# A change to a kernel

A Trainium2 kernel in Tile. Each change is traced through the code before it is run; then its result is given, and at the end why.

## The inputs

From the reference program:

~~~python
D_MODEL = 1024
BATCH = 1
SEQ = 512
DEPTH = 2
HEAD_DIM = 64
MIX_WIDTH = D_MODEL
ATT_Q_HEADS = (MIX_WIDTH // 2) // HEAD_DIM
ATT_KV_HEADS = 2
ATT_GROUP = ATT_Q_HEADS // ATT_KV_HEADS
ATT_WIDTH = ATT_Q_HEADS * HEAD_DIM
ATT_KV_WIDTH = ATT_KV_HEADS * HEAD_DIM
WINDOW = 128
BLOCK = 128
RWKV_HEADS = (MIX_WIDTH // 4) // HEAD_DIM
RWKV_WIDTH = RWKV_HEADS * HEAD_DIM
DECAY_LORA = 64
ICLR_LORA = 64
GATE_LORA = 128
RWKV_GN_EPS = 64e-5
CONV_WIDTH = MIX_WIDTH - ATT_WIDTH - RWKV_WIDTH
CONV_K = 3
ATT_PROJ_WIDTH = ATT_WIDTH + 2 * ATT_KV_WIDTH
RWKV_SIZES = (RWKV_WIDTH, RWKV_WIDTH, RWKV_WIDTH, DECAY_LORA, ICLR_LORA, GATE_LORA)
RWKV_PROJ_WIDTH = 3 * RWKV_WIDTH + DECAY_LORA + ICLR_LORA + GATE_LORA
CONV_PROJ_WIDTH = 3 * CONV_WIDTH
PROJ_WIDTH = ATT_PROJ_WIDTH + RWKV_PROJ_WIDTH + CONV_PROJ_WIDTH
D_FF = 2816
N_MOD = 9
EPS = 1e-6
kernel_name = "hymba_style_hybrid_swa_rwkv7_shortconv_macaron_adaln"
_drawn_inputs = setup_inputs
def setup_inputs(seed: int = 0) -> dict:
    key = jax.random.key(seed)
    ks = iter(jax.random.split(key, 32))
    nrm = lambda shape, s: jax.random.normal(next(ks), shape, jnp.float32) * s
    L, D = DEPTH, D_MODEL
    return {
        'x': nrm((BATCH, SEQ, D), 1.0),
        'c': nrm((BATCH, D), 1.0),
        'w_ada': nrm((L, D, N_MOD * D), 0.1 * D ** -0.5),
        'b_ada': nrm((L, N_MOD * D), 0.01),
        'g_ffn1': 1.0 + nrm((L, D), 0.05),
        'w_ffn1_in': nrm((L, D, 2 * D_FF), D ** -0.5),
        'w_ffn1_out': nrm((L, D_FF, D), D_FF ** -0.5),
        'g_mix': 1.0 + nrm((L, D), 0.05),
        'w_mix_in': nrm((L, D, PROJ_WIDTH), D ** -0.5),
        'w_mix_out': nrm((L, MIX_WIDTH, D), MIX_WIDTH ** -0.5),
        'att_q_gain': 1.0 + nrm((L, HEAD_DIM), 0.05),
        'att_k_gain': 1.0 + nrm((L, HEAD_DIM), 0.05),
        'att_sinks': nrm((L, ATT_Q_HEADS), 1.0),
        'rwkv_mu': jax.random.uniform(next(ks), (L, RWKV_PROJ_WIDTH), jnp.float32),
        'rwkv_w0': jax.random.uniform(next(ks), (L, RWKV_WIDTH), jnp.float32, -6.0, -1.0),
        'rwkv_w_w2': nrm((L, DECAY_LORA, RWKV_WIDTH), 0.1 * DECAY_LORA ** -0.5),
        'rwkv_a0': nrm((L, RWKV_WIDTH), 0.1),
        'rwkv_a_w2': nrm((L, ICLR_LORA, RWKV_WIDTH), 0.1 * ICLR_LORA ** -0.5),
        'rwkv_g_w2': nrm((L, GATE_LORA, RWKV_WIDTH), GATE_LORA ** -0.5),
        'rwkv_k_k': 1.0 + nrm((L, RWKV_WIDTH), 0.1),
        'rwkv_k_a': 1.0 + nrm((L, RWKV_WIDTH), 0.1),
        'rwkv_r_k': nrm((L, RWKV_HEADS, HEAD_DIM), 0.1),
        'rwkv_gn_w': 1.0 + nrm((L, RWKV_WIDTH), 0.05),
        'rwkv_gn_b': nrm((L, RWKV_WIDTH), 0.01),
        'conv_w': nrm((L, CONV_K, CONV_WIDTH), CONV_K ** -0.5),
        'g_ffn2': 1.0 + nrm((L, D), 0.05),
        'w_ffn2_in': nrm((L, D, 2 * D_FF), D ** -0.5),
        'w_ffn2_out': nrm((L, D_FF, D), D_FF ** -0.5),
    }
def setup_inputs(seed=0):
    import zlib
    import numpy as np
    out = dict(_drawn_inputs(seed))
    spreads = {}
    factors = {'att_q_gain': 6.777,
     'att_k_gain': 7.327,
     'att_sinks': 12.419,
     'rwkv_w_w2': 8.0,
     'rwkv_a0': 3.526,
     'rwkv_a_w2': 3.645,
     'rwkv_gn_w': 3.338,
     'rwkv_gn_b': 8.0}
    for name, (base, spread) in spreads.items():
        noise = np.random.default_rng([zlib.crc32(name.encode()), seed]).standard_normal(out[name].shape)
        drawn = base * np.exp(spread * noise) if base else spread * noise
        out[name] = __import__('jax').numpy.asarray(drawn.astype(out[name].dtype))
    for name, factor in factors.items():
        out[name] = (out[name] * factor).astype(out[name].dtype)
    return out
~~~

## The kernel

This version passes the check below. Parts that the changes do not touch are left out, as marked.

~~~python
import math
from contextlib import ExitStack, contextmanager, nullcontext
import concourse.bass as bass
import concourse.tile as tile
from concourse import mybir
from concourse._compat import with_exitstack
F32 = mybir.dt.float32
F32R = mybir.dt.float32r
I32 = mybir.dt.int32
AF = mybir.ActivationFunctionType
ALU = mybir.AluOpType
AXL = mybir.AxisListType
ORDER = mybir.DependencyInfo(mybir.DependencyClass.Sync, mybir.DependencyReason.DATA)
P = 128
D = 1024
T = 512
L = 2
KD = D // P
FF = 2816
NF = FF // P
EPS = 1e-6
GN_EPS = 64e-5
NB = T // P
CH = 64
NC = T // CH
HB = math.exp(-0.5) / 2
BASE = 16
QE = False
TILES = ("key", "value", "q0", "q1", "q2", "q3", "lo", "k0", "r0", "v0", "c0", "u0", "o0", "k1", "r1", "v1", "gate", "c1", "u1", "o1")
STEPS = ("c0","w1","S00","x0","w1","C00","x1","c1","w1",4,"q0","q1",4,"q2","q3","D01","x2","x3","T0",4,"q4","q5","D02","x4","x5",4,"q6","q7",2,"T1",2,"u","D03","v","x6","x7","D11",2,"r","S10",1,"a0","a1","C10",1,"n0","n1","a2","l0","a3","l1","n2","n3",2,"S12","a4","l2","a5","l3",2,"C12","S13","n4","n5","a6","l4","a7","l5",2,"C13","n6","n7",1,"l6","l7",1)
PAD = 26
# ... lines 32 to 42 stand in the diff
    cols, n = {}, 0
    for name, w in spec:
        cols[name] = (n, n + w)
        n += w
    return cols, n
PAR, NPAR = _columns((
    ("b_ada", 72), ("g1", 8), ("gm", 8), ("g2", 8), ("qg", 1), ("kg", 1), ("sinks", 8),
    ("mu", 8), ("w0", 2), ("a0", 2), ("kk", 2), ("ka", 2), ("rk", 2), ("gnw", 2), ("gnb", 2),
    ("cw", 6),
))
CON, NCON = _columns((
    ("ident", P), ("bones", P), ("su", CH), ("iu", CH), ("diag", CH),
    ("lev0", CH), ("lev1", CH), ("i64", CH), ("mc", P), ("mp", P), ("mq", P),
))
@with_exitstack
def trunk_kernel(ctx, tc, ins, out, layers=L, phases=("ffn1", "mix", "ffn2")):
    nc = tc.nc
    PSUM = bass.MemoryType.PSUM
    const = ctx.enter_context(tc.tile_pool(name="const", bufs=1))
    small_ = ctx.enter_context(tc.tile_pool(name="small", bufs=2))
    hp_ = ctx.enter_context(tc.tile_pool(name="hres", bufs=1))
    wp = ctx.enter_context(tc.tile_pool(name="wp", bufs=3))
    hn0 = ctx.enter_context(tc.tile_pool(name="hn0", bufs=2))
    hnp = ctx.enter_context(tc.tile_pool(name="hnp", bufs=2 * KD - 2))
    hnp.tile([P, GAP // 4], F32, name="gap", tag="gap", bufs=1)
    sp = ctx.enter_context(tc.tile_pool(name="sp", bufs=2))
    ps = ctx.enter_context(tc.tile_pool(name="ps", bufs=4, space=PSUM))
    dram = ctx.enter_context(tc.tile_pool(name="dram", bufs=1, space=bass.MemoryType.DRAM))
    tt, stt, ts = nc.vector.tensor_tensor, nc.vector.scalar_tensor_tensor, nc.vector.tensor_scalar
    act, mm = nc.scalar.activation, nc.tensor.matmul
    def E(name="e", dt=F32):
        return sp.tile([P, T], dt, name=name, tag="e", bufs=4)
    BANKS = ("mm", "r0", "r1", "x")
    turn = [0]
    def psum(shape, name, tag="x"):
        return ps.tile(shape, F32, name=name, tag=tag, bufs=2)
    def psmm(tags=("mm",)):
        turn[0] += 1
        return psum([P, T], "ps_mm", tags[turn[0] % len(tags)])
    def mm3(acc, w, k, x, sl, start, stop):
        wH, wL, xH, xL = w[0][:, k], w[1][:, k], x[0][:, sl], x[1][:, sl]
        mm(acc, wH, xH, start=start, stop=False)
        mm(acc, wH, xL, start=False, stop=False)
        mm(acc, wL, xH, start=False, stop=stop)
    def mm6(acc, w, k, x, start, stop):
        for n, (a, b) in enumerate(((0, 0), (0, 1), (1, 0))):
            for sl in HALVES:
                mm(acc[:, sl], w[a][:, k], x[b][:, sl], start=start and n == 0 and sl is HALVES[0], stop=stop and n == 2, skip_group_check=True)
    def split(hi, lo, src):
        nc.scalar.copy(hi, src)
        return nc.vector.tensor_sub(lo, src, hi.bitcast(F32))
    def rows_of(k, names):
        pool = hnp if k else hn0
        return tuple(pool.tile([P, T], F32R, name=n, tag="hn") for n in names)
    ALL = slice(0, T)
# ... lines 98 to 136 left out
    todo = [(l, i, k) for l in range(layers) for i in range(9) for k in range(KD)][2 * KD :]
    def ada_dot(out_, w, crep):
        stt(w, w, 1.0, crep, ALU.mult, ALU.mult, accum_out=out_)
    silu_c = []
    def ada_plan(plan, bufs, crow):
        begun, last, done, rows = {}, [], [0], {}
        for p, own in plan:
            last.extend((p, b, todo.pop(0)) for b in own)
        def load(p):
            for n in range(done[0], len(last)):
                q, b, (l, i, k) = last[n]
                if n in rows or q > p + 1 or any(last[m][1] == b for m in range(done[0], n)):
                    continue
                rows[n] = bufs[b]
                nc.gpsimd.dma_start(bufs[b], ins["wadaT"][l, i, k])
        def dot(p, behind=None):
            n = done[0]
            if n == len(last) or last[n][0] != p:
                return
            l, i, k = last[n][2]
            if (l, i) not in mod:
                mod[l, i] = const.tile([P, KD], F32, name=f"mod{l}_{i}")
            k0 = begun.setdefault((l, i), k)
            with tc.issue_after(behind.ins) if behind else nullcontext():
                ada_dot(mod[l, i][:, k : k + 1], rows[n], crow[0])
                if k == KD - 1 or n == len(last) - 1:
                    v = mod[l, i][:, k0 : k + 1]
                    tt(v, v, prm(l, "b_ada")[:, i * KD + k0 : i * KD + k + 1], ALU.add)
            done[0] += 1
            load(p)
        return load, dot
# ... lines 168 to 181 left out
    def norm(l, g, ish, isc, ss, whole_=False):
# ... lines 183 to 187 left out
        def stats(sl):
# ... lines 189 to 192 left out
            act(r, pt, AF.Sqrt, bias=vals["eps"], scale=1.0 / D)
# ... lines 194 to 229 left out
    def projector(srcs, hn, tags, pts=None, ahead=0, ready=None):
# ... lines 231 to 234 left out
        if pts is None:
# ... lines 236 to 238 left out
            for sl in (first_, second_):
                for k in range(KD):
                    for w, pt in zip(ws, pts):
                        mm3(pt[:, sl], w, k, hn[k], sl, k == 0 and sl is first_, k == KD - 1 and sl is second_)
                    yield
        else:
            ws.extend(None for _ in pts)
# ... lines 246 to 257 left out
    def residual(pt, i, gate, ss, sl=ALL):
        done = stt(h[i][:, sl], pt, gate[:, i : i + 1], h[i][:, sl], ALU.mult, ALU.add)
        add_ss(ss, i, sl)
        return done
    def last_residual(pt, i, gate, ss, sl):
        residual(pt, i, gate, None, sl)
        return None if ss is None else square(i, sl)
    HAND = {mybir.EngineType.DVE, mybir.EngineType.Activation}
    def close(tiles, gate, ss, steps, raws):
        stats, spread, apply, low, ahead = steps
        lo_, hi_ = HALVES
        def run(pt, seq, sl, first, at=()):
            for n, (w, k, x) in enumerate(seq):
                mm3(pt, w, k, x, sl, first and n == 0, n == len(seq) - 1)
                for m, f in at:
# ... lines 273 to 281 left out
        with tc.manual_schedule(engines=HAND):
            for i, pt, rest, seq in tiles:
                first = pt is None
                pt = bank() if first else pt[:, : T // 2]
                run(pt, rest, lo_, first)
                into_ss(half(i, pt, lo_), lo_)
            (i, _, _, seq), (i2, _, _, seq2) = tiles
# ... lines 289 to 307 left out
    def ffn(l, w_in, w_pair, w_s, hn, im, ss, upcoming, then, ready, first=None, late=None):
# ... lines 309 to 312 left out
        with tc.tile_pool(name="act", bufs=1) as ap_:
            com = {n: tuple(ap_.tile([P, 4, H2], F32R, name=x, tag="com", bufs=8) for x in ("comH", "comL")) for n in ("P1", "P2", "T3", "T4")}
            ap_.tile([P, (512 - GAP) // 4], F32, name="gap", tag="gap")
            R = [ap_.tile([P, 2, 2, T], F32, name="raw", tag="raw", bufs=NU) for _ in range(NU)]
            spare = [R[-2][:, 0], R[-2][:, 1], R[-1][:, 0], R[-1][:, 1]]
            flat = lambda x: x.rearrange("p i t -> p (i t)")
            n_first = 4 if first else 2
            tiles = (t for t in projector([w_in[l, j, g] for j in range(2 * n_first) for g in range(2)], hn, BANKS[:3], first, 1, ready) if t is not None)
            waiting, done, after, low = [], [None], [None], [None]
# ... lines 322 to 340 left out
            def combine(name):
                tags = {"P1": "first", "P2": "sum1", "T3": "first"} if first else {"P1": "crep", "P2": "sum1", "T3": "crep"}
# ... lines 343 to 367 left out
            crow = []
            load_rows, dot_ = ada_plan(list(DOTS[l, im].items()), [flat(R[n // 2][:, n % 2]) for n in range(4, 4 + 8)], crow)
            def begin_rows():
                crow.append(ap_.tile([P, D], F32, name="crow", tag="crep", bufs=1))
                nc.sync.dma_start(crow[0], silu_c[0])
            def dots(behind, p):
                dot_(p, behind)
            def pair_in(p):
                load_rows(p)
                A = lambda g, kh: w_pair[l, p, g, kh]
                turns = ("r0", "r1") if p % 2 else ("r1", "r0")
                pD, pF, pG = (psum([P, 2, H2], n, t) for n, t in zip(("ps_d", "ps_f", "ps_g"), ("mm",) + turns))
                X = R[p // 2][:, p % 2]
                half_ = lambda n: E(n).rearrange("p (i t) -> p i t", i=2)
                alone, second_ = p == n_first == 2, p == n_first + 1 == 3
                S = raw(A(1, 0), ("sum0", "sum1")[p % 2], after_="a00")
# ... lines 384 to 389 left out
                a00 = raw(A(0, 0), ("first", "third")[p % 2], "a00")
# ... lines 391 to 402 left out
                for f in waiting:
                    done[0] = f()
                waiting.clear()
                dots(done[0], p)
# ... lines 407 to 423 left out
                mark = tt(S, S, a01, ALU.add)
                dots(mark, p)
# ... lines 426 to 428 left out
                mark = tt(s2, pF, s2, ALU.add)
                act(s2, s2, AF.Silu)
                dots(mark, p)
                third = hl(a00)
                prod(pD, third, T3, False)
                mark = tt(up, pD, up, ALU.add)
                dots(mark, p)
                tt(X[:, :, hi_], up, s2, ALU.mult)
                mark = corner(X)
                dots(mark, p)
# ... lines 439 to 443 left out
                waiting.append(rest)
# ... lines 445 to 448 left out
            def sum_of(u):
                n, src = 4 * size[u], [w_s[l, 1, kh, :, tall[u]].rearrange("p k m c -> p (k m) c") for kh in range(2)]
                if u < 5:
                    S_[u] = ap_.tile([P, KD, P], F32, name="sum", tag=("sum1", "third", "crep", "first", "sum0")[u], bufs=1)
# ... lines 453 to 457 left out
            def out_product(rest):
# ... lines 459 to 461 left out
                pD, pF, pG = ([psum([P, 2, H2], n, t) for _ in range(2)] for n, t in (("ps_d", "x"), ("ps_f", "mm"), ("ps_g", "r0")))
# ... lines 463 to 467 left out
                def load(name, u):
# ... lines 469 to 502 left out
                    elif name == "A3":
                        if u < 5:
                            w = ap_.tile([P, KD, P], F32, name="sum", tag=("sum1", "third", "crep", "first", "sum0")[u], bufs=1)
# ... lines 506 to 517 left out
                def weights(name, u):
# ... lines 519 to 525 left out
                    at = 0
                    for m, w in enumerate(ready_.pop((name, u))):
# ... lines 528 to 530 left out
                        split(*(x[:, at : at + n] for x in pair), w)
                        at += n
# ... lines 533 to 615 left out
                def step(t):
# ... lines 617 to 626 left out
                    for _ in unit(t):
# ... lines 628 to 642 left out
                def update(q, ms):
                    pt = plan[q][2]
                    half, sl, _ = plan[q][4][0]
# ... lines 646 to 653 left out
                def nothing(t):
                    for _ in unit(t):
                        pass
                with tc.manual_schedule(engines=HAND):
                    load("W", 1)
                    prepare(end - 2)
                    ahead(0, early[0], True)
                    prepare(end - 1)
                    ahead(1, early[1], True)
                    nothing(end - 2)
                    nothing(end - 1)
                    update(5, range(4))
                    prepare(end)
                    sqs = squares(hi_, range(4))
                    total(sqs, hi_)
                    nothing(end)
                    ahead(2, early[2], True)
                    prepare(end + 1)
                    nothing(end + 1)
                    stats(hi_)
                    load("W", 3)
                    prepare(end + 2)
                    nothing(end + 2)
                    spread(hi_)
                    prepare(end + 3)
                    nothing(end + 3)
                    nothing(end + 4)
                    apply(hi_, range(4))
                    for n, m in enumerate(unit(len(units) - 1)):
                        update(6, (m,))
                        sqs = squares(lo_, (m,))
                        if n < 3:
                            apply(hi_, range(4 + n, 5 + n))
                        total(sqs, lo_)
                    stats(lo_)
                    if silu:
                        act(E("none")[:, :1], vals["eps"], AF.Silu)
                    apply(hi_, range(7, KD))
                    spread(lo_)
                    apply(lo_, range(KD))
                    ahead(3, early[3], True)
                    lead[0] = (hi_, lo_)
                    low_()
                    return ()
            when = dict(zip((9, 11, 12, 13, 14, 15) if first else range(6), (0, 1, "P1", "P2", "T3", "T4")))
            beside = lambda m: m in when and (combine if type(when[m]) is str else whole)(when[m])
            for p in range(NP):
                if p < n_first:
                    X = R[p // 2][:, p % 2]
                    for i in range(2):
                        j = 2 * p + i
                        pg = next(tiles)
                        beside(2 * j)
                        pu = next(tiles)
                        if j == 1 and not first:
                            load_rows(1)
# ... lines 710 to 715 stand in the diff
                            up = E("up")
                            tt(s, pg, rstd, ALU.mult)
                            act(s, s, AF.Silu, bias=bias[:, 2 * j : 2 * j + 1])
                            stt(up, pu, -1.0, rstd, ALU.mult, ALU.mult)
                            mark = stt(X[:, i], up, bias[:, 2 * j + 1 : 2 * j + 2], s, ALU.subtract, ALU.mult)
                        else:
                            act(s, pg, AF.Silu)
                            mark = stt(X[:, i], s, -1.0, pu, ALU.mult, ALU.mult)
                        if i:
                            mark = corner(X)
                        beside(2 * j + 1)
                        if first:
                            for _ in range(5 - i if p == 1 else 3):
                                dots(mark, p)
                else:
                    if not crow:
                        begin_rows()
                    after[0] = loads[-2] if p <= n_first + 1 else None
                    pair_in(p)
                    after[0] = None
            return out_product(waiting.pop())
    def mix(l, hn, ss, mp, then, ready):
        wi, wo1, wo2 = ins["wmi"], ins["wmo1"], ins["wmo2"]
        def small(name, w, bufs=2):
            return mp.tile([P, w], F32, name=name, tag=name, bufs=bufs)
        def pair(name):
            return rows_of(name != "y4", (name + "H", name + "L"))
        def S(q, name, shape=(P, T)):
            return mp.tile(list(shape), F32, name=f"{name}{q}", tag=f"s{q}", bufs=8)
        def U(q, name, shape):
            return mp.tile(shape, F32, name=f"{name}{q}", tag=f"u{q}", bufs=4)
        def EQ(q, name):
            return mp.tile([P, T], F32, name=name, tag=f"e{q}", bufs=2)
        def EA(name):
            return mp.tile([P, T], F32, name=name, tag="ea", bufs=3)
        def A(name):
            return mp.tile([P, T], F32, name=name, tag="att", bufs=2)
        def headsum(src, name, tag="x"):
            pt = psum([P, T], name, tag)
            mm(pt, cst("bones"), src, start=True, stop=True)
            return pt
        def behind(m, other):
            if other is not None:
                tc.add_manual_dep(m.ins, other.ins.name, ORDER, reason="neighbours on the array run together")
        chunks = lambda t: t.rearrange("p (c t) -> p c t", t=CH)
        blocks = lambda t: t.rearrange("p (b c) -> p b c", c=P)
        lw = mp.tile([P, 2 * P], F32, name="lw", tag="lw")
        nc.sync.dma_start(lw, ins["lora"][l])
        mu, cwp = prm(l, "mu"), prm(l, "cw")
        cm = small_.tile([P, KD], F32, name="cm", tag="cg")
        ts(cm, mod[l, 5], 1.0, None, ALU.add)
        done = set()
        k_, r_, v_, yr = {}, {}, {}, {}
        got = {}
# ... lines 770 to 773 left out
        def products():
# ... lines 775 to 798 left out
            own = [U(1, n, [P, D]) for n in ("crow", "wada", "wada", "wada")]
            load_rows, dot = ada_plan([(n, (n % 3,)) for n in range(len(MIX_DOTS))], own[1:], own)
            nc.gpsimd.dma_start(own[0], silu_c[0])
            load_rows(1)
            for name in TILES:
# ... lines 804 to 833 left out
                    if len(sqs) == 4:
                        yield
                        pq = psum([P, T], "ps_q")
                        with tc.manual_schedule(engines={mybir.EngineType.PE}):
                            for i in range(4):
                                mm(pq[32 * i : 32 * i + 32], cst("bones")[:, CH - 16 : CH + 16], sqs[i], start=True, stop=True)
                        qs = EA("qsum")
                        nc.scalar.copy(qs, pq)
                        yield
                        pq = psum([P, NB, P], "ps_qt")
                        for b in range(NB):
                            nc.tensor.transpose(pq[:, b], qs[:, b * P : (b + 1) * P], cst("ident"))
                        act(rq.rearrange("p (b i g) -> p b i g", i=4, g=2), pq.rearrange("p b (i g r) -> p b i g r", i=4, g=2)[:, :, :, :, 0], AF.Sqrt, bias=vals["eps64"])
                        nc.vector.reciprocal(rq, rq)
                elif name == "lo":
                    got["lo"] = shifted(pt, 6, S(1, "lo"))
                    act(got["lo"][:64], got["lo"][:64], AF.Tanh)
                elif kind in into:
                    into[kind][q] = shifted(pt, {"r": 0, "k": 2, "v": 4}[kind] + q, S(q, kind))
                elif name == "gate":
                    gd = shifted(pt, 7, mp.tile([P, T], F32, name="gd", tag="gd"))
                    act(gd, gd, AF.Tanh, scale=0.5)
                    ts(gd, gd, 0.5, 0.5, ALU.mult, ALU.add)
                    got["gd"] = gd
                elif kind == "c":
                    cc = EA("conv_c")
                    nc.scalar.copy(cc, pt)
                    conv[q] = cc
                elif kind == "u":
                    u = EA("conv_u")
                    tt(u, pt, conv[q], ALU.mult)
                    cv = mp.tile([P, T], F32, name="conv_y", tag="cv", bufs=1) if q == 0 else EA("conv_y")
                    ts(cv, u, cwp[:, 4 + q : 5 + q], None, ALU.mult)
                    stt(cv[:, 1:], u[:, : T - 1], cwp[:, 2 + q : 3 + q], cv[:, 1:], ALU.mult, ALU.add)
                    stt(cv[:, 2:], u[:, : T - 2], cwp[:, q : q + 1], cv[:, 2:], ALU.mult, ALU.add)
                    conv[q] = cv
                else:
                    cv = conv[q]
                    tt(cv, pt, cv, ALU.mult)
                    yc.append(cv)
                if name in MIX_DOTS:
                    dot(MIX_DOTS.index(name), got["moved"])
                if seen >= {"key", "value", "q0", "q1", "q2", "q3"}:
                    done.add("att")
                for q in range(2):
                    if seen >= {"lo", f"k{q}", f"r{q}", f"v{q}"}:
                        done.add(f"rwkv{q}")
            xs = [pair(f"y{k}") for k in range(6)]
            for k in (4, 5):
                split(*xs[k], yc[k - 4])
            done.add("in")
            while "ya" not in done:
                yield "stuck"
# ... lines 887 to 899 stand in the diff
                last.append((i, load_w(wo1[l, i], KD, None, hl), psmm()))
            got["last"] = last
            for i, w, pt in last:
                for n, k in enumerate((4, 0, 1, 2, 3, 5)):
                    mm3(pt[:, : T // 2], w, k, xs[k], HALVES[0], n == 0, False)
                    if n % 2:
                        yield
        def rwkv(q):
            R = f"r{q}"
            c1 = slice(q, q + 1)
            cw = slice(q * P, (q + 1) * P)
            lo = got["lo"]
            pw, pa = (psum([P, T], n, R) for n in ("ps_w", "ps_a"))
            with tc.manual_schedule(engines={mybir.EngineType.PE}):
                for sl in HALVES:
                    for pt, r in ((pw, rows[0]), (pa, rows[1])):
                        mm(pt[:, sl], lw[r, cw], lo[r, sl], start=True, stop=True, skip_group_check=True)
            yield 1.7
            kp = prm(l, "kk")[:, c1]
            sq = EQ(q, "kksq")
            act(sq, k_[q], AF.Square, scale=kp)
            d0 = EQ(q, "decay")
            act(d0, pw, AF.Tanh, bias=got["w0h"][:, c1], scale=0.5)
            act(d0, d0, AF.Exp, bias=vals["nhb"], scale=-HB)
            a_ = S(q, "a")
            act(a_, pa, AF.Tanh, bias=got["a0h"][:, c1], scale=0.5)
            pk = headsum(sq, "ps_kk", R)
            yield 0.9
            ts(a_, a_, 0.5, 0.5, ALU.mult, ALU.add)
            Pt = S(q, "P")
            for c in range(NC):
                cs = slice(c * CH, (c + 1) * CH)
                nc.vector.tensor_tensor_scan(Pt[:, cs], d0[:, cs], zero, 1.0, ALU.mult, ALU.add)
            pc = small(f"pc{q}", NC)
            nc.vector.tensor_copy(pc, Pt[:, CH - 1 :: CH])
            rn = EQ(q, "rn")
            ts(rn, pk, 1e-24, None, ALU.max)
            act(rn, rn, AF.Sqrt)
            iP = S(q, "iP")
            nc.vector.reciprocal(iP, Pt)
            nc.vector.reciprocal(rn, rn)
            kk = S(q, "kk")
            stt(kk, k_[q], kp, rn, ALU.mult, ALU.mult)
            t = EQ(q, "k2")
            ts(t, a_, -1.0, prm(l, "ka")[:, c1], ALU.add, ALU.mult)
            k2 = k_[q]
            stt(k2, t, 1.0, k2, ALU.add, ALU.mult)
            bo = S(q, "bonus")
            stt(bo, r_[q], prm(l, "rk")[:, c1], k2, ALU.mult, ALU.mult)
            pb = headsum(bo, "ps_bo", R)
            yield 0.9
            AR = U(q, "AR", [P, 2, NC, CH])
            tt(AR[:, 0, :, 1:], chunks(Pt)[:, :, : CH - 1], chunks(kk)[:, :, 1:], ALU.mult)
            nc.vector.tensor_copy(AR[:, 0, :, 0], chunks(kk)[:, :, 0])
# ... lines 954 to 960 left out
            def pairs(src, name, other):
                M = U(q, name, [P, 2, NB, 2, CH])
                pts = [psum([P, NB, 2, CH], "ps_c", R) for _ in range(2)]
# ... lines 964 to 1002 left out
            AX = U(q, "AX", [P, 2, NB, 2, CH])
# ... lines 1004 to 1043 left out
            X = S(q, "X", (P, 2, NB, CH))
# ... lines 1045 to 1047 left out
                    for b in range(NB):
                        for c in range(2):
                            mm(pt[rows[c], e, b], lhs[rows[c], e, b], rhs[rows[c], e, b], start=True, stop=True)
                return pt
            for lev in range(2):
                px = each("ps_x", LT, T_)
                tt(X, px, rep2(f"lev{lev}", NB), ALU.mult)
                yield 1.3
                if lev == 0:
                    p1 = each("ps_t", TT, X)
                    tt(T_, T_, p1, ALU.subtract)
                    yield 1.3
                p2 = each("ps_tt", X, TT)
                tt(TT, TT, p2, ALU.subtract)
                yield 1.3
            Wn = AX.rearrange("p e b a t -> p e b (a t)")
            for e in range(2):
                pt = psum([P, NB, P], "ps_w2", R)
                for b in range(NB):
                    for c in range(2):
                        mm(pt[rows[c], b], TT[rows[c], e, b], Wn[rows[c], e, b], start=True, stop=True)
                other = nc.scalar.mul(Wn[:, e], pt, -1.0)
                yield 1.1
            GT = chunks(S(q, "GT"))
            N = chunks(S(q, "N"))
            pgs = [psum([P, 2, NB, CH], "ps_gn", R) for _ in range(2)]
            ce = [(c, e) for c in range(2) for e in range(2)]
            with tc.manual_schedule(engines={mybir.EngineType.PE}):
                for b in range(NB):
                    for c, e in ce:
                        m = mm(pgs[c][rows[e], 0, b], Wn[rows[c], e, b, :CH], beN[rows[c], b, rows[e]], start=True, stop=True)
                        behind(m, other)
                    for c, e in ce:
                        mm(pgs[c][rows[e], 1, b], kaN[rows[c], b, rows[e]], vN[rows[c], b, rows[e]], start=True, stop=False)
                    for c, e in ce:
                        mm(pgs[c][rows[e], 1, b], beN[rows[c], b, rows[e]], Wn[rows[c], e, b, CH:], start=False, stop=True)
            for c, pg in enumerate(pgs):
                tt(GT[:, c::2], pg[:, 0], rep("i64", NB), ALU.add)
                other = tt(N[:, c::2], pg[:, 1], pc[:, c::2].unsqueeze(2).to_broadcast([P, NB, CH]), ALU.mult)
            yield 2.2
            St = S(q, "St", (P, NC, CH))
            nc.vector.tensor_copy(St[:, 1], N[:, 0])
            RT = S(q, "RT")
            y = S(q, "y")
            pos = [psum([P, 2, NB, CH], "ps_o", R) for _ in range(2)]
            with tc.manual_schedule(engines={mybir.EngineType.PE}):
                for b in range(NB):
                    for c, e in ce:
                        m = mm(pos[c][rows[e], 0, b], Wn[rows[c], e, b, :CH], B_[rows[c], e, b, 1], start=True, stop=True)
                        behind(m, other)
                    for c, e in ce:
                        mm(pos[c][rows[e], 1, b], Wn[rows[c], e, b, CH:], B_[rows[c], e, b, 1], start=True, stop=False)
                    for c, e in ce:
                        mm(pos[c][rows[e], 1, b], vN[rows[c], b, rows[e]], K_[rows[c], e, b, 1], start=False, stop=True)
# ... lines 1102 to 1107 stand in the diff
                for e in range(2):
                    mm(pt[rows[e]], GT[rows[e], c], St[rows[e], c], start=True, stop=True)
                stt(St[:, c + 1], pt, pc[:, c : c + 1], N[:, c], ALU.mult, ALU.add)
                yield 0.6
            pt = psum([P, NC, CH], "ps_ys", R)
            for c in range(1, NC):
                for e in range(2):
                    mm(pt[rows[e], c], St[rows[e], c], RT[rows[e], c * CH : (c + 1) * CH], start=True, stop=True)
            tt(chunks(y)[:, 1:], chunks(y)[:, 1:], pt[:, 1:], ALU.add)
            yield 1.2
            sq = EQ(q, "gnsq")
            act(sq, y, AF.Square)
            pv = headsum(sq, "ps_v", R)
            rs = EQ(q, "gnrs")
            act(rs, pv, AF.Sqrt, bias=vals["gneps"], scale=1.0 / CH)
            nc.vector.reciprocal(rs, rs)
            stt(y, y, prm(l, "gnw")[:, c1], rs, ALU.mult, ALU.mult)
            stt(y, y, prm(l, "gnb")[:, c1], bo, ALU.add, ALU.add)
            yield 0.9
            if q == 0:
                got["gw"] = mp.tile([P, 2 * P], F32, name="gw", tag="lw")
                nc.sync.dma_start(got["gw"], ins["gw2"][l])
            while "gd" not in got:
                yield 0.0
            pg = psum([P, T], "ps_g", R)
            mm(pg, got["gw"][:, cw], got["gd"], start=True, stop=True)
            tt(y, y, pg, ALU.mult)
            yr[q] = y
            yield 0.9
        def attention():
            kt, V, qr, rq = got["kt"], got["V"], got["qr"], got["rq"]
            snk = prm(l, "sinks").rearrange("p (i g) -> p g i", g=2)
            def scores(b):
                qs = slice(b * P, (b + 1) * P)
                both = [mp.tile([P, 4, P], F32, name="Sc", tag="Sc", bufs=2) for _ in range(2)]
                if b == 0:
                    for Sc in both:
                        nc.gpsimd.memset(Sc, -1e30)
                for i0 in (0, 2):
                    pts = [psum([P, 2, 2, P], "ps_sc") for _ in range(2)]
                    with tc.manual_schedule(engines={mybir.EngineType.PE}):
                        for i in range(2):
                            for g, pt in enumerate(pts):
                                if b:
                                    m = mm(pt[:, i].rearrange("p a c -> p (a c)"), qr[rows[g], i0 + i, qs], kt[rows[g], (b - 1) * P : (b + 1) * P], start=True, stop=True)
                                else:
                                    m = mm(pt[:, i, 1], qr[rows[g], i0 + i, qs], kt[rows[g], qs], start=True, stop=True)
                                behind(m, free[0])
                    for Sc, pt in zip(both, pts):
                        if b:
                            nc.scalar.copy(Sc[:, i0 : i0 + 2], pt[:, :, 0])
                        free[0] = nc.vector.copy_predicated(Sc[:, i0 : i0 + 2], rep("mq", 2).bitcast(I32), pt[:, :, 1])
                    yield 1.0
# ... lines 1161 to 1204 left out
            done.add("ya")
        prod = products()
        live, waiting = {}, {"rwkv0": lambda: rwkv(0), "rwkv1": lambda: rwkv(1), "att": attention}
# ... lines 1208 to 1218 left out
        while more or live:
            for n in [n for n in waiting if n in done]:
                live[n] = waiting.pop(n)()
            if more and not live:
                product_step()
            for n in list(live):
                cost = next(live[n], None)
                if cost is None:
                    del live[n]
# ... lines 1228 to 1241 left out
        for n in range(2):
            w = load_w(wo2[l, n], 6)
            for d in range(3):
# ... lines 1245 to 1248 left out
                residual(pt, i, cm, ss)
# ... lines 1250 to 1252 left out
        return close([(i, pt, seq(w, (6, 7)), seq(w, (4, 0, 1, 2, 3, 5, 6, 7))) for i, w, pt in got["last"]], cm, ss, steps, (None, None))
# ... lines 1254 to 1264 left out
    def begin(pool):
# ... lines 1266 to 1272 left out
        def fetch(i, m):
            wa[i, m] = pool.tile([P, 2, D], F32, name="wada", tag="wada", bufs=6)
# ... lines 1275 to 1321 left out
        def warm(n):
            for _ in range(n):
                mm(pw.rearrange("p (a b) -> p a b", b=P), ones_r, wide, start=True, stop=True)
        warm(3)
        crep = pool.tile([P, D], F32, name="crep", tag="crep")
# ... lines 1327 to 1331 left out
        silu_c.append(dram.tile([P, D], F32, name="silu_c", tag="silu_c", bufs=1))
# ... lines 1333 to 1341 left out
        with tc.manual_schedule(engines=HAND | {mybir.EngineType.PE}):
# ... lines 1343 to 1350 left out
            def turned():
# ... lines 1352 to 1355 left out
                act(r, pt, AF.Sqrt, bias=vals["eps"], scale=1.0 / D)
# ... lines 1357 to 1368 left out
            for step in STEPS:
                if type(step) is int:
                    for _ in range(step):
                        product()
                elif step[0] == "w":
                    warm(int(step[1:]))
                elif step[0] == "x":
                    split(*xs[int(step[1])], h[int(step[1])])
                elif step[0] == "c":
                    c_row(int(step[1]))
                elif step[0] == "q":
                    square_(int(step[1]))
                elif step[0] == "T":
                    total(int(step[1]))
                elif step == "u":
                    turned()
                elif step == "r":
                    spread()
                elif step[0] in "anl":
                    normed(step[0], int(step[1]))
                elif step == "v":
                    nc.vector.reciprocal(r, r)
                else:
                    {"S": sums, "C": columns, "D": dots}[step[0]](int(step[1]), int(step[2]))
        nc.sync.dma_start(silu_c[0], crep)
        pt = psum([P, T], "ps_brow")
        with tc.manual_schedule(engines={mybir.EngineType.PE}):
            for n in range(2):
                for c in range(4):
                    k = 4 * n + c
                    mm(pt[32 * c : 32 * c + 32].rearrange("p (n c) -> p n c", c=P), col["sh0"][:, k : k + 1].to_broadcast([P, 32]), w4[:, :, k], start=n == 0, stop=n == 1)
        brow = E("brow")
        nc.scalar.copy(brow, pt)
        pt = psum([P, 4], "ps_bias")
        for n in range(4):
            mm(pt[:, n : n + 1], brow[:, n * P : (n + 1) * P], part, start=True, stop=True)
        bias = small_.tile([P, 4], F32, name="bias", tag="bias", bufs=1)
        nc.vector.tensor_copy(bias, pt)
        return hn, pts, (rstd, bias)
    with tc.tile_pool(name="first", bufs=1) as fp:
        hn, first, late = begin(fp)
    ready = None
    for n, (l, p) in enumerate(seq):
        im = what[p][1]
        nss = new_ss() if n + 1 < len(seq) else None
        nxt, ws = [], []
        def then():
            if nss is None:
                return [lambda *_: None] * 5
            nhn, scale, *steps = normed(n + 1, nss)
            nxt.append(nhn)
            scale()
            srcs = first_weights(n + 1)
            return steps + [lambda k, raw, here=False: ws.append(load_w(srcs[k], KD, raw, None, here))]
        if p == "mix":
            with tc.tile_pool(name="mix", bufs=1) as mp:
                marks = mix(l, hn, nss, mp, then, ready)
        else:
            w = "w1" if p == "ffn1" else "w2"
            marks = ffn(l, ins[w + "i"], ins[w + "p"], ins[w + "s"], hn, im, nss, first_weights(n + 1) if nss else (), then, ready, first, late if first else None)
        first = None
        hn, ready = (nxt[0], (ws, marks)) if nxt else (None, None)
def lay_out(i):
    import numpy as np
    a = {}
    c = np.ascontiguousarray
    a["xT"] = c(i["x"][0].T).reshape(KD, P, T)
    a["cT"] = c(i["c"].reshape(KD, P).T)
    wT = i["w_ada"].reshape(L, D, 9, KD, P).transpose(0, 2, 3, 4, 1)
    a["wadaT"] = c(wT)
    wN = i["w_ada"][0].reshape(KD, P, 9, 4, 2 * P).transpose(2, 3, 1, 0, 4).reshape(9, 4, P, 2, D)
    wR = wT[0].reshape(9, 4, 2, P, D).transpose(0, 1, 3, 2, 4)
    a["wa0"] = c(np.stack([np.stack([(wR if f"D{j}{m}" in STEPS else wN)[1 - j, m] for m in range(4)]) for j in range(2)]))
    a["crep"] = c(np.broadcast_to(i["c"].reshape(1, D), (P, D)))
    for n, w in (("w1", "w_ffn1_in"), ("w2", "w_ffn2_in")):
        a[n + "i"] = c(i[w].reshape(L, KD, P, 2, NF, P)[:, :, :, :, :8].transpose(0, 4, 3, 2, 1, 5))
        wp = i[w].reshape(L, 2, 4, P, 2, NF // 2, 2, P).transpose(0, 5, 4, 1, 3, 6, 2, 7)
        a[n + "p"] = c(wp.reshape(L, NF // 2, 2, 2, P, KD, P))
    for n, w in (("w1s", "w_ffn1_out"), ("w2s", "w_ffn2_out")):
        a[n] = c(i[w].reshape(L, NF // 2, 2, P, 2, 4, P).transpose(0, 4, 2, 3, 1, 5, 6))
    pairs = np.concatenate([np.r_[g * CH : (g + 1) * CH] for t in range(4) for g in (t, 4 + t)])
    rw = lambda j: np.r_[768 + j * P : 768 + (j + 1) * P]
    cv = lambda j: np.r_[1792 + j * P : 1792 + (j + 1) * P]
    cols_ = {"key": np.r_[512:640], "value": np.r_[640:768], "lo": rw(6), "gate": rw(7)}
    cols_.update({f"q{j}": pairs[j * P : (j + 1) * P] for j in range(4)})
    for j in range(2):
        cols_.update({f"r{j}": rw(j), f"k{j}": rw(2 + j), f"v{j}": rw(4 + j), f"c{j}": cv(2 + j), f"u{j}": cv(4 + j), f"o{j}": cv(j)})
    order = [cols_[n] for n in TILES]
    wm = i["w_mix_in"][:, :, np.concatenate(order)]
    a["wmi"] = c(wm.reshape(L, KD, P, 20, P).transpose(0, 3, 2, 1, 4))
    wo = i["w_mix_out"]
    w1 = wo[:, np.concatenate([pairs, np.r_[768:1024], np.r_[512:768]])]
    a["wmo1"] = c(w1.reshape(L, KD, P, KD, P).transpose(0, 3, 2, 1, 4))
    w2 = wo[:, 512:768, : 6 * P].reshape(L, 2, P, 2, 3, P)
    a["wmo2"] = c(w2.transpose(0, 3, 2, 4, 1, 5).reshape(L, 2, P, 6, P))
    a["lora"] = c(np.concatenate([i["rwkv_w_w2"], i["rwkv_a_w2"]], axis=1))
    a["gw2"] = c(i["rwkv_g_w2"])
    def cols(v, n):
        return v.reshape(L, n, P).transpose(2, 0, 1)
    def twice(v):
        return np.concatenate([v, v], axis=1).T[:, :, None]
    sinks = i["att_sinks"][:, [0, 4, 1, 5, 2, 6, 3, 7]]
    a["par"] = c(np.concatenate([
        cols(i["b_ada"], 72), cols(i["g_ffn1"], 8), cols(i["g_mix"], 8), cols(i["g_ffn2"], 8),
        twice(i["att_q_gain"]), twice(i["att_k_gain"]), np.broadcast_to(sinks[None], (P, L, 8)),
        cols(i["rwkv_mu"], 8), cols(i["rwkv_w0"], 2), cols(i["rwkv_a0"], 2), cols(i["rwkv_k_k"], 2),
        cols(i["rwkv_k_a"], 2), cols(i["rwkv_r_k"].reshape(L, 256), 2), cols(i["rwkv_gn_w"], 2),
        cols(i["rwkv_gn_b"], 2), cols(i["conv_w"].reshape(L, 768), 6),
    ], axis=2))
    r, s = np.arange(P)[:, None], np.arange(P)[None, :]
    u, v = r % CH, np.arange(CH)[None, :]
    def lower(k, u, v):
        return (u >> (k + 1) == v >> (k + 1)) & ((u >> k) & 1 == 1) & ((v >> k) & 1 == 0)
    con = [r == s, r // CH == s // CH, u < v, u <= v]
    con += [u // BASE == v // BASE, lower(4, u, v), lower(5, u, v)]
    con += [u == v, r <= s, r > s, s <= r]
    a["con"] = c(np.concatenate([np.asarray(x, np.float32) for x in con], axis=1))
    return a
def kernel(**inputs):
# ... lines 1488 to 1497 left out
    return np.ascontiguousarray(res.results[0]["out"].reshape(D, T).T)[None]
~~~

## The check

Each version is built for the chip and then run in the instruction-level simulator with its race detector on. The run must end, and the outputs must be finite and agree with the reference within bounds. A version can fail by a data race, a semaphore race, a deadlock, NaN or inf, wrong values, a read of memory that it has not written, or a refusal by the build. The simulator fills memory that was never written with NaN and refuses most reads of bytes that still belong to an earlier tile. Tile gives a tile its slot at its first write; tiles of one tag take their slots in the order in which the code first writes them, while other ready work may be reordered; a deadlock over slots is found when the kernel is built.

## Change 1, to the kernel above

~~~diff
--- before.py
+++ after.py
@@ -32,11 +32,12 @@
 GAP = 448
 GROUPS = ((0, 12), (12, 22))
 DOTS = {
-    (0, 0): {1: (0, 1, 2, 3, 4, 5, 6, 7), 2: (0, 1, 2, 3, 0), 3: (1, 2, 3), 4: (0, 1, 2, 3, 1), 5: (4, 5, 6, 7), 6: (4, 5, 6, 7), 7: (4, 5, 6, 7), 8: (5, 6, 7, 5), 9: (6, 7, 6), 10: (7, 7)},
-    (0, 6): {2: (0, 1, 2, 3), 3: (4, 5, 6, 7), 4: (2, 3, 4, 5), 5: (6, 7, 2, 3), 6: (5, 6, 7, 4), 7: (5, 6, 7, 4), 8: (5, 6, 7, 5), 9: (6, 7, 6), 10: (7, 7)},
-    (1, 6): {2: (0, 1), 3: (4, 5), 4: (2, 3), 5: (6, 7)},
+    (0, 0): {1: (0, 1, 2, 3, 4, 5, 6, 7), 2: (0, 1, 2, 3, 0), 4: (1, 2, 3), 5: (4, 5, 6, 7), 6: (4, 5, 6, 7), 7: (4, 5, 6, 7), 8: (5, 6, 7), 9: (6, 7), 10: (7,)},
+    (0, 6): {2: (0, 1, 2, 3), 3: (4, 5, 6, 7), 4: (2, 3, 4, 5), 5: (6, 7, 2, 3), 6: (5, 6, 7, 4), 7: (5, 6, 7, 4), 8: (5, 6, 7), 9: (6, 7), 10: (7,)},
+    (1, 6): {2: (0, 1), 3: (4, 5), 4: (2, 3)},
 }
 DOTS[1, 0] = DOTS[0, 6]
+LATE_DOTS = 8
 MIX_DOTS = ("q1", "q2", "q3", "lo", "k0", "r0")
 RWKV_WORK, ATT_WORK, FILL_WORK = 29.8, 15.2, 129.6
 def _columns(spec):
@@ -710,6 +711,8 @@
                         if first and not crow:
                             begin_rows()
                             load_rows(0)
+                        if first and j == 6:
+                            load_rows(3)
                         s = E("silu")
                         if first and j < 2:
                             rstd, bias = late
@@ -887,13 +890,24 @@
             for k in range(4):
                 split(*xs[k], qr[:, k])
             got["xs"] = xs
+            late = []
             for i in range(KD - 2):
+                if not late and "u0" in done:
+                    late = [U(0, n, [P, D]) for n in ("crow", "wada", "wada", "wada")]
+                    load_late, late_dot = ada_plan([(n, (n % 3,)) for n in range(LATE_DOTS)], late[1:], late)
+                    nc.gpsimd.dma_start(late[0], silu_c[0])
+                    load_late(1)
+                    left_ = list(range(LATE_DOTS))
                 w = load_w(wo1[l, i, :, :6], 6)
                 pt = psmm()
                 for k in (4, 5, 0, 1, 2, 3):
                     mm6(pt, w, k, xs[k], k == 4, k == 3)
                     yield
-                residual(pt, i, cm, None)
+                mark = residual(pt, i, cm, None)
+                if late and i:
+                    for n in left_[: 2 if i < KD - 3 else None]:
+                        late_dot(n, mark)
+                    del left_[: 2 if i < KD - 3 else None]
             last = []
             for i in (6, 7):
                 hl = tuple(mp.tile([P, KD, P], F32R, name=x, tag="u0", bufs=4) for x in ("wH", "wL"))
@@ -1102,6 +1116,7 @@
             for c, po in enumerate(pos):
                 tt(chunks(RT)[:, c::2], po[:, 0], AR[:, 1, c::2], ALU.add)
                 nc.scalar.copy(chunks(y)[:, c::2], po[:, 1])
+            done.add(f"u{q}")
             yield 2.2
             for c in range(1, NC - 1):
                 pt = psum([P, CH], "ps_s", R)
~~~

### Trace

1. The diff, hunk by hunk.
- Hunk 1: `DOTS` changes its lists for (0,0), (0,6), (1,6) and the alias (1,0). `LATE_DOTS = 8` is new. It touches the order in which `todo` is consumed and the row buffers `flat(R[n // 2][:, n % 2])`.
- Hunk 2: `load_rows(3)` at `j == 6` in the first ffn. It touches the GpSimd DMA queue and the R buffers.
- Hunk 3: four tiles of tag `u0` (bufs 4, [P, D]), a second `ada_plan` in mix, a DMA from `silu_c[0]`, and `late_dot` after `residual`.
- Hunk 4: `done.add(f"u{q}")` in `rwkv`.

2. Does the count of dots match `todo`? `todo` holds 2·9·8 − 16 = 128 entries.
- Old: (0,0) 8+5+3+5+4+4+4+4+3+2 = 42; mix 6; (0,6) 6·4+4+3+2 = 33; (1,0) 33; mix 6; (1,6) 8. The total is 128.
- New: (0,0) 8+5+3+4+4+4+3+2+1 = 34; mix 6+8; (0,6) 24+3+2+1 = 30; (1,0) 30; mix 6+8; (1,6) 6. The total is 34+14+30+30+14+6 = 128.
- This holds only if `late` begins in both mixes. If it never began, no pop would fail, but 16 entries would stay unprocessed; see step 6.

3. Is each `mod` finished before use? Position n in `todo` is (i−2)·8+k for layer 0, and 56+8i+k for layer 1.
- First ffn: 0–33, which covers i = 2 to 5 in full and i = 6 for k = 0, 1. Mix needs i = 3, 4, 5 (`mod[l, 5]` for `cm`), which end at 31.
- Mix 0: the early plan takes 34–39 and finishes i = 6. The late plan takes 40–47, all of i = 7. Both are needed by `then()`, which runs after the products loop.
- ffn2 of layer 0: 48–77. That is i = 8 (48–55), layer 1 i = 0 and 1 (56–71), and i = 2 for k = 0–5.
- ffn1 of layer 1: 78–107. It finishes i = 2 at 79, then i = 3, 4 and i = 5 (96–103), and i = 6 for k = 0–3.
- Mix 1: the early plan takes 108–113 (i = 6 k = 4–7, i = 7 k = 0, 1). The late plan takes 114–121 (i = 7 k = 2–7, i = 8 k = 0, 1).
- Last ffn: 122–127, i = 8 k = 2–7.
- A plan that ends inside an i adds `b_ada` over `k0 : k + 1` through `n == len(last) - 1`, and the next plan starts with a fresh `begun`. No column gets the bias twice or misses it.

4. Run plan (0,0) by hand. `load` skips an entry with q > p+1, or one with an undone earlier entry on the same buffer.
- `load_rows(0)` loads n0–7 (p=1) into buffers 0–7.
- p=1 makes 5+4 = 9 calls for 8 entries. After n0 is done, `load(1)` loads n8 (q=2, buffer 0), and then n9–11. n12 (buffer 0) waits for n8. The ninth call returns at `last[n][0] != p`.
- p=2 makes 3+3 = 6 calls for 5 entries. n12 loads after n8. n13–15 have q=4 > 3 and are not loaded.
- p=3 has no entries, so no `load(3)` comes from `dot`. Hunk 2 covers this: at j=6, `load_rows(3)` loads n13–15 into buffers 1, 2, 3. `pair_in(4)` also starts with `load_rows(4)`, which adds n16–19 (q=5, buffers 4–7).

5. Do row buffers collide with results? Buffer b is the X of pair p = 4+b.
- Buffer 0 is the X of p=4. Its last dot is n12 at p=2.
- Buffers 1, 2, 3 are the X of p = 5, 6, 7. Their last dots are at p=4.
- Buffer 4 (p=8) is last used at p=7, buffer 5 at p=8, buffer 6 at p=9, and buffer 7 (R[5][:,1]) at p=10. Each is read one pair before its X is written.
- `pair_in` prints five `dots` calls, and the longest list for p ≥ 4 has 4 entries.
- (0,6): p=8 (5,6,7), p=9 (6,7) and p=10 (7) are prefixes of the old lists. The chain loads n24 after n20, n27 after n25, and n29 after n28, each at `load(p)` with q ≤ p+1. (1,6) is a prefix as well, with buffers 2 and 3 loaded after the first dot of p=3.
- The row loads and the dots are tracked accesses to R tiles, so Tile supplies the waits.

6. Which name sets `"u0" in done`?
- `TILES` also contains "u0". The printed products loop adds only "att", "rwkv{q}", "in" to `done`; tile names go to `seen`. So the only printed source is hunk 4.
- The condition is tested at the start of each i from 0 to 5, after `"ya"` is done.
- rwkv0 starts once "v0" is seen, with ten input tiles still to be produced. Attention must end before the loop starts.
- The pacing lines 1208–1218 and 1228–1241 are left out, so the trip at which `late` begins cannot be computed from the printed code.

7. Run `left_` for each starting trip. Here KD−3 = 5.
- Start at i=0 or 1: i=1 does 0, 1; i=2 does 2, 3; i=3 does 4, 5; i=4 does 6, 7; i=5 finds the list empty.
- Start at i=5: the slice `[:None]` does all eight.
- Any start inside the loop therefore finishes the plan.
- Loads: `load_late(1)` loads n0 and n1 (buffers 0, 1). dot 0 loads nothing new. dot 1 calls `load(2-1)`, which is `load(1)`, and takes n2 (q=2). dot 2 calls `load(2)` and takes n3 on buffer 0, with n0 done. dot 6 loads n7. `rows[n]` exists before every dot.
- `crow[0]` is `late[0]`, written by the new DMA from `silu_c[0]`, which `begin` wrote.

8. Can tag `u0` deadlock? It has four slots.
- The rwkv(0) tiles are `AR`, the `pairs` results (`B_`, `K_`) and `AX`/`Wn`, plus anything in the omitted lines.
- The last printed reads are the `pos` matmuls (`Wn`, `B_`, `K_`) and `tt(chunks(RT)[:, c::2], po[:, 0], AR[:, 1, c::2], ALU.add)`. `done.add` follows them. The rest of `rwkv` uses no tile of tag `u0`.
- So the four late tiles are first written after all those reads are traced, and those reads depend on nothing from the late plan.
- The `hl` tiles for i = 6, 7 take four `u0` slots next. They wait for the late dots, all traced by i=5. Each dot depends on its DMA and is queued behind `mark`, the `residual` of the same trip, which was traced earlier. The `hl` users come later, so every edge points backward in trace order.
- All three row tiles are written (n0, n1, n2).
- Sizes: [P, D] fp32 is 4096 B, the same as `AR` (2·8·64·4 = 4096 B) and `hl` (8·128·4 = 4096 B). The pool does not grow.

9. Are the operands legal?
- `ada_dot` is a Vector `stt` with two SBUF inputs, both starting at partition 0, so the quadrant hang of the Trainium skill (VectorE: DVE Perf Modes) does not apply.
- The DMAs are fp32 to fp32 over 128 partitions with 4 KiB contiguous rows.
- `residual` returns `done`, an instruction with `.ins`. `add_ss(None, ...)` gets the same arguments as before.
- No PSUM tile is added.

10. Weighing.
- The counts match 128, every `mod` column is written before its use, and no buffer overlaps a live X.
- The riskiest new access is the reuse of the `u0` slots. It is closed by the place of `done.add(f"u{q}")` after the last `AR` read, and by the `i < KD - 3 else None` slice that drains the dots before `hl`.
- The remaining possibility is that `late` never begins, which would leave `mod[0, 7]` missing. That depends on omitted pacing lines and is not shown by the printed code.
- The version is expected to pass.

Verdict before the run: it passes the check (chance of passing: 80 in 100).

### Result

The version passed the check. It also gave the right result on a Trainium2 chip.

## Why change 1 passed

A near version read memory that it had not written, or went out of bounds:

~~~text
RuntimeError: Attempt to read data for sbuf tensor mod0_7_7124 (id: 780) accessed memory that's partially uninitialized
~~~

From that version to this one:

~~~diff
--- before.py
+++ after.py
@@ -893,10 +893,10 @@
             late = []
             for i in range(KD - 2):
-                if not late and "rwkv0" not in live and "rwkv0" not in waiting:
+                if not late and "u0" in done:
                     late = [U(0, n, [P, D]) for n in ("crow", "wada", "wada", "wada")]
                     load_late, late_dot = ada_plan([(n, (n % 3,)) for n in range(LATE_DOTS)], late[1:], late)
                     nc.gpsimd.dma_start(late[0], silu_c[0])
                     load_late(1)
-                    at = iter(range(LATE_DOTS))
+                    left_ = list(range(LATE_DOTS))
                 w = load_w(wo1[l, i, :, :6], 6)
                 pt = psmm()
@@ -905,7 +905,8 @@
                     yield
                 mark = residual(pt, i, cm, None)
-                if late and i > 0:
-                    for n, _ in zip(at, range(2 if i < KD - 3 else LATE_DOTS)):
+                if late and i:
+                    for n in left_[: 2 if i < KD - 3 else None]:
                         late_dot(n, mark)
+                    del left_[: 2 if i < KD - 3 else None]
             last = []
             for i in (6, 7):
@@ -1116,4 +1117,5 @@
                 tt(chunks(RT)[:, c::2], po[:, 0], AR[:, 1, c::2], ALU.add)
                 nc.scalar.copy(chunks(y)[:, c::2], po[:, 1])
+            done.add(f"u{q}")
             yield 2.2
             for c in range(1, NC - 1):
@@ -1442,5 +1444,4 @@
         first = None
         hn, ready = (nxt[0], (ws, marks)) if nxt else (None, None)
-        print("LEFT", n, len(todo))
 def lay_out(i):
     import numpy as np
~~~

The weakest place was the late plan in mix, which must do all eight dots for `mod[0, 7]` (positions 40–47 of `todo`). The rule comes from the code: `dot` does only entry `done[0]` and returns when `last[n][0] != p`, so one skipped index stops the plan for good.

The near version drew indices with `zip(at, range(2))`. `zip` pulls from `at` first, so each trip of two takes a third index and drops it. The trip does 0 and 1 and loses 2. The next call has p=3 against `last[2][0]` = 2 and returns, as does every later call. Columns 2 to 7 of `mod0_7` are never written, which fits the message's "partially uninitialized". The tile exists only because dot 0 ran, so `late` did begin there, before i=5, where `range(LATE_DOTS)` would have done all eight. The reader is likely the `normed` work in `then()`; the message does not name it.

The passing version slices `left_[: 2 if i < KD - 3 else None]` and deletes exactly that slice, so 0 to 7 arrive in order. `done.add(f"u{q}")` lets the plan start before `rwkv(0)` has ended, so no later than before; whether the old start condition with the list would also pass is not run. The right result on the chip comes from its own run.

The trace in hindsight. The forecast was right. Step 7 decided it by running `left_` through 0 to 7. Step 7 is false about the first loads: n2 has q=2, which is not > p+1, and a buffer of its own, so `load_late(1)` loads n0, n1 and n2, and the `load(1)` after dot 1 takes nothing new. Its conclusion, that `rows[n]` exists before every dot, stands. Step 5 is false about plan (1,6): buffers 2 and 3 are loaded by `load_rows(3)` at the start of `pair_in(3)`, before the first dot of p=3. Step 5 also gives buffer 7 an X, but there are only NF // 2 = 11 pairs, p = 0 to 10, so no pair 11 writes it. The counts of steps 2 and 3 recount to 128. Step 10 named the `u0` slot reuse as riskiest; the near version broke on the dot index order instead. Steps 6 and 10 rested on left-out pacing lines; the pass settles that `late` begins in both mixes. Step 8 rested on omitted lines for the `u0` tiles; the build settles that no slot deadlock arises.

To carry over. When work items are fed to a helper that acts only on its next expected index and otherwise returns silently, run the index source by hand across trips and check that no index is consumed and dropped. `zip` with a shared iterator first and a shorter `range` second loses one item per call.
